# A change to a kernel

A Trainium2 kernel in raw Bass. Each change is traced through the code before it is run; then its result is given, and at the end why.

## The inputs

From the reference program:

~~~python
D_MODEL = 1024
BATCH = 1
SEQ = 512
DEPTH = 2
DEC_BATCH = 8
DEC_SEQ = 16
PAST_LEN = 256
CHUNK = 64
N_HEADS = 8
HEAD_DIM = 64
ATT_W = N_HEADS * HEAD_DIM
IDX_HEADS = 4
IDX_DIM = 64
TOPK_MAX = 256
CONV_W = 512
CONV_K = 3
D_FF = 2816
Q_BLOCK = 64
ROPE_THETA = 10000.0
EPS = 1e-6
NEG = -1e30
IDX_SCALE = (IDX_DIM ** -0.5) * (IDX_HEADS ** -0.5)
IN_SIZES = (ATT_W, ATT_W, ATT_W, IDX_HEADS * IDX_DIM, IDX_DIM, IDX_HEADS, CONV_W, CONV_W, CONV_W, 2 * D_MODEL)
W_IN_COLS = sum(IN_SIZES)
kernel_name = 'dsa_shortconv_macaron_stream_step'
_drawn_inputs = setup_inputs
def setup_inputs(seed: int = 0) -> dict:
    key = jax.random.key(seed)
    ks = jax.random.split(key, 20)
    f = jnp.float32
    def w(k, shape, fan_in):
        return jax.random.normal(k, shape, f) * (fan_in ** -0.5)
    def gain(k, shape):
        return 1.0 + 0.01 * jax.random.normal(k, shape, f)
    return {
        'x_prompt': jax.random.normal(ks[0], (BATCH, SEQ, D_MODEL), f),
        'x_sample': jax.random.normal(ks[1], (DEC_BATCH, DEC_SEQ, D_MODEL), f),
        'cache_k': jax.random.normal(ks[2], (DEPTH, DEC_BATCH, PAST_LEN, N_HEADS, HEAD_DIM), f),
        'cache_v': jax.random.normal(ks[3], (DEPTH, DEC_BATCH, PAST_LEN, N_HEADS, HEAD_DIM), f),
        'cache_kidx': jax.random.normal(ks[4], (DEPTH, DEC_BATCH, PAST_LEN, IDX_DIM), f),
        'state_conv': jax.random.normal(ks[5], (DEPTH, DEC_BATCH, CONV_K - 1, CONV_W), f),
        'ffn1_norm': gain(ks[6], (DEPTH, D_MODEL)),
        'ffn1_up': w(ks[7], (DEPTH, D_MODEL, 2 * D_FF), D_MODEL),
        'ffn1_down': w(ks[8], (DEPTH, D_FF, D_MODEL), D_FF),
        'mix_norm': gain(ks[9], (DEPTH, D_MODEL)),
        'w_in': w(ks[10], (DEPTH, D_MODEL, W_IN_COLS), D_MODEL),
        'conv_w': w(ks[11], (DEPTH, CONV_K, CONV_W), CONV_K),
        'w_branch': w(ks[12], (DEPTH, ATT_W + CONV_W, D_MODEL), ATT_W),
        'w_out': w(ks[13], (DEPTH, D_MODEL, D_MODEL), D_MODEL),
        'ffn2_norm': gain(ks[14], (DEPTH, D_MODEL)),
        'ffn2_up': w(ks[15], (DEPTH, D_MODEL, 2 * D_FF), D_MODEL),
        'ffn2_down': w(ks[16], (DEPTH, D_FF, D_MODEL), D_FF),
        'final_norm': gain(ks[17], (D_MODEL,)),
    }
def setup_inputs(seed=0):
    import zlib
    import numpy as np
    out = dict(_drawn_inputs(seed))
    spreads = {}
    factors = {'ffn1_norm': 4.025,
     'ffn2_norm': 51.784,
     'final_norm': 188.797,
     'mix_norm': 3.648,
     'cache_k': 3.185,
     'cache_v': 4.357}
    for name, (base, spread) in spreads.items():
        noise = np.random.default_rng([zlib.crc32(name.encode()), seed]).standard_normal(out[name].shape)
        drawn = base * np.exp(spread * noise) if base else spread * noise
        out[name] = __import__('jax').numpy.asarray(drawn.astype(out[name].dtype))
    for name, factor in factors.items():
        out[name] = (out[name] * factor).astype(out[name].dtype)
    return out
~~~

## The kernel

This version passes the check below. Parts that the changes do not touch are left out, as marked.

~~~python
from contextlib import ExitStack
import numpy as np
import concourse.bass as bass
from concourse import mybir
D_MODEL, SEQ, DEPTH, STREAMS, NEW, PAST = 1024, 512, 2, 8, 16, 256
HEADS, HD, ATT_W = 8, 64, 512
IDX_HEADS, CONV_W, D_FF = 4, 512, 2816
EPS = 1e-6
TOP_PROMPT = min(256, SEQ // 4)
TOP_STREAM = min(256, (PAST + NEW) // 4)
P = 128
T = SEQ + STREAMS * NEW
HALF = T // 2
KB = D_MODEL // P
TT = T // P
FB = D_FF // P
GROUPS = [8, 7, 7]
# ... lines 18 to 30 stand in the diff
NEG = -1e30
TAKEN = -3.0e38
MASK = -float(2 ** 100)
IDX_UNITS = [(t, h) for t in (3, 2, 1) for h in range(IDX_HEADS)] + [(4, h) for h in range(IDX_HEADS)]
IDX_COLS = {1: 2 * P, 2: 3 * P, 3: 4 * P, 4: PAST + P}
# ... lines 36 to 39 left out
for _b in range(STREAMS):
    ATT_UNITS.append(("stream", _b, 0))
    ATT_UNITS += [("prompt", (4 * _b + i) // HEADS, (4 * _b + i) % HEADS) for i in range(4)]
NU = len(ATT_UNITS)
GROUP_OF, _g = [], -1
for _kind, _, _h in ATT_UNITS:
    _g += 1 if _kind == "stream" or _h % 2 == 0 else 0
# ... lines 47 to 54 stand in the diff
    PIECES[_i * (NU + 1) // (LATE_CONV * KB)].append(divmod(_i, KB))
F = mybir.dt.float32
R = mybir.dt.float32r
B16 = mybir.dt.bfloat16
ALU = mybir.AluOpType
ACT = mybir.ActivationFunctionType
AX = mybir.AxisListType.X
def build(nc, wts, x_in, gains_in, cos_in, sin_in, ident_in, bmask_in, convw_in, state_in,
          kcache_in, vcache_in, kidx_in, y_out, k_out, v_out, ki_out, conv_out):
    ctx = ExitStack()
    with ctx:
        spot = [(nc.sbuf_base + 31) // 32 * 32]
        def at(name, shape, dt, offset):
            return nc.alloc_sbuf_tensor_at(name, shape, dt, offset=offset)
# ... lines 69 to 73 left out
        x, _ = new("x", [P, KB, T])
        h_hi, _ = new("h_hi", [P, KB, T], R)
        h_lo, _ = new("h_lo", [P, KB, T], R)
        g_hi, _ = new("g_hi", [P, KB, T], R)
        g_lo, _ = new("g_lo", [P, KB, T], R)
        w_raw, _ = new("w_raw", [P, 2, KB * P])
        w_hi, _ = new("w_hi", [P, 2, KB * P], R)
        w_lo, _ = new("w_lo", [P, 2, KB * P], R)
        m_hi, mix_at = new("m_hi", [P, KB, T], R)
        m_lo, _ = new("m_lo", [P, KB, T], R)
        part = 4 * T
        qT = at("qT", [P, AB, T], F, mix_at)
        kT = at("kT", [P, AB, T], F, mix_at + 4 * part)
        qiT = at("qiT", [P, 2, T], F, mix_at + 8 * part)
        kiT = at("kiT", [P, T], F, mix_at + 10 * part)
        v_sb = at("v_sb", [P, TT, ATT_W], F, mix_at + 11 * part)
        masks = at("masks", [P, 10 * P], B16, mix_at + 15 * part)
        cos_t, _ = new("cos_t", [P, T])
        sin_t, _ = new("sin_t", [P, T])
        r, _ = new("r", [P, T])
        sq, sq_at = new("sq", [P, T])
# ... lines 95 to 100 stand in the diff
        qi_diag = at("qi_diag", [P, 2, 4, P], F, cache_at + 12 * KB * P)
        assert 4 * 9 * P + 4 * SLOTS <= 8 * KB * P
        tmp, _ = new("tmp", [P, 3, T])
        prob, prob_at = new("prob", [P, 2, 4 * P])
        bmask_f = at("bmask_f", [P, P], F, prob_at)
        prob3 = at("prob3", [P, 4 * P], F, mix_at + 10 * part)
        pT = at("pT", [P, 2, 4 * P], F, mix_at + 8 * part)
        probs = [prob[:, 0, :], prob[:, 1, :], prob3[:, :]]
        s_mask, _ = new("s_mask", [P, IDX_COLS[4]], B16)
        bmask, _ = new("bmask", [P, P], B16)
        ident, _ = new("ident", [P, P])
        ident_b, _ = new("ident_b", [P, P], B16)
        spread, _ = new("spread", [P, 2, HEADS, NEW], B16)
        ones, _ = new("ones", [P, 1])
        gains, _ = new("gains", [P, (3 * DEPTH + 1) * KB])
        gain, _ = new("gain", [P, KB])
        convw, _ = new("convw", [P, CB, 3])
        state, _ = new("state", [P, CB, STREAMS, 2])
        tails, _ = new("tails", [P, CB, 2 + 2 * STREAMS])
        top8, _ = new("top8", [P, 4, 8])
        wi, _ = new("wi", [P, TT, IDX_HEADS])
        r_tok, _ = new("r_tok", [P, TT])
        neg_max, _ = new("neg_max", [P, 4])
        total, _ = new("total", [P, 4])
        inv, _ = new("inv", [P, 4])
        waited, _ = new("waited", [P, 1])
        lin = [ctx.enter_context(nc.psum_tensor(f"lin{i}", [P, 2, 512], F)) for i in range(2)]
# ... lines 128 to 133 stand in the diff
        def res(slot):
            return lin[slot][:, :, 0:HALF]
        def flat(slot):
            return lin[slot][:, :, :].rearrange("p a n -> p (a n)")
        class Signal:
            def __init__(self, name, per_layer, ahead=0):
                self.sem = ctx.enter_context(nc.semaphore(name))
                self.per_layer, self.ahead = per_layer, ahead
            def count(self, L, k):
                return L * self.per_layer + (k + self.ahead)
# ... lines 144 to 148 left out
        lo_ready = Signal("lo_ready", TILES)
        tile_done = Signal("tile_done", TILES)
        evacuated = Signal("evacuated", RESULTS, 2)
# ... lines 152 to 158 left out
        h_hi_done = Signal("h_hi_done", 3 * KB, KB)
        h_ready = Signal("h_ready", 3 * KB, KB)
        sum_done = Signal("sum_done", 3, 1)
        mean_done = Signal("mean_done", 3, 1)
# ... lines 163 to 173 stand in the diff
        idx_products = Signal("idx_products", 16)
        relu_done = Signal("relu_done", 16)
        idx_added = Signal("idx_added", 16)
        scores_ready = Signal("scores_ready", 1)
# ... lines 178 to 195 left out
        pv_done = Signal("pv_done", NU)
# ... lines 197 to 202 left out
        m_ready = Signal("m_ready", KB)
# ... lines 204 to 212 left out
        def _(sp):
            for s in range(2):
                sp.dma_start(w_raw[:, s, :], wts[s]).then_inc(raw_in[s], 16)
            with sp.Fori(0, ALL_TILES // 2) as i:
                for s in range(2):
                    sp.wait_ge(lo_ready.sem, 2 * i + (s + 1))
                    sp.dma_start(w_raw[:, s, :], wts[2 * i + (s + 2)]).then_inc(raw_in[s], 16)
        @block.gpsimd
        def _(pool):
            with pool.Fori(0, ALL_TILES // 2 + 1) as i:
                for s in range(2):
                    pool.wait_ge(hi_ready.sem, 2 * i + (s + 1))
                    nc.gpsimd.tensor_tensor(w_lo[:, s, :], w_raw[:, s, :], w_hi[:, s, :].bitcast(F),
                                            ALU.subtract).then_inc(lo_ready.sem, 1)
        @block.tensor
        def _(pe):
            def passes(out, s, c, rhs_hi, rhs_lo, first, last):
                whi, wlo = w_hi[:, s, c * P:(c + 1) * P], w_lo[:, s, c * P:(c + 1) * P]
                for n, (w, a) in enumerate(((whi, rhs_hi), (whi, rhs_lo), (wlo, rhs_hi))):
                    for half in range(2):
# ... lines 233 to 245 stand in the diff
                pe.wait_ge(evacuated.sem, evacuated.count(L, m - 1))
                pe.wait_ge(lo_ready.sem, lo_ready.count(L, n + 1))
                for c in range(KB):
                    if c == KB - 1:
                        sum_squares(L, p)
# ... lines 251 to 264 stand in the diff
                for half in range(2):
                    ins = nc.tensor.matmul(bank[:, 2 + half, 0:HALF], ones[:, 0:1].to_broadcast([P, P]),
                                           acc[:, half * HALF:(half + 1) * HALF], start=True, stop=True)
                ins.then_inc(sum_done.sem, 1)
# ... lines 269 to 288 left out
            def idx_unit(L, u):
                t, h = IDX_UNITS[u]
                out = bank[:, u % 4, :]
                lane = slice(64 * (h % 2), 64 * (h % 2) + 64)
                if u >= 4:
                    pe.wait_ge(relu_done.sem, relu_done.count(L, u - 3))
                if t < 4:
                    ins = nc.tensor.matmul(out[:, 0:IDX_COLS[t]], qiT[lane, h // 2, t * P:(t + 1) * P],
                                           kiT[lane, 0:IDX_COLS[t]], start=True, stop=True)
                else:
                    pe.wait_ge(qi_placed.sem, qi_placed.count(L, h + 1))
                    for pair in range(4):
                        nc.tensor.matmul(out[:, 0:PAST], qi_diag[:, h % 2, pair, :], ki_cache[:, pair, :],
                                         start=pair == 0, stop=pair == 3)
                    ins = nc.tensor.matmul(out[:, PAST:PAST + P], qiT[lane, h // 2, SEQ:T], kiT[lane, SEQ:T],
                                           start=True, stop=True)
                ins.then_inc(idx_products.sem, 1)
# ... lines 306 to 340 left out
            def weigh(L, u):
# ... lines 342 to 355 left out
                else:
                    lane = slice(64 * (h % 2), 64 * (h % 2) + 64)
                    for b in range(nb):
                        ins = nc.tensor.matmul(out[lane, 0:P], v_sb[:, b, h * HD:(h + 1) * HD],
                                               pT[:, u % 2, b * P:(b + 1) * P], start=b == 0, stop=b == nb - 1)
                ins.then_inc(pv_done.sem, 1)
            pe.wait_ge(ones_set, 1)
            with pe.Fori(0, DEPTH) as L:
# ... lines 364 to 401 stand in the diff
                pe.wait_ge(masks_ready.sem, masks_ready.count(L, 1))
                pe.wait_ge(evacuated.sem, evacuated.count(L, m))
                for step in range(NU + 3):
                    if step < NU:
                        logits(L, step)
                    for tile, c in PIECES[step]:
                        n, m = CONV_AT + EARLY_CONV + tile, CONV_RES + EARLY_CONV + tile
                        if c == 0:
                            pe.wait_ge(evacuated.sem, evacuated.count(L, m))
                            pe.wait_ge(lo_ready.sem, lo_ready.count(L, n + 1))
                        ins = passes(res(0), n % 2, c, h_hi[:, c, :], h_lo[:, c, :], c == 0, c == KB - 1)
                        if c == KB - 1:
                            ins.then_inc(tile_done.sem, 1)
# ... lines 415 to 418 left out
                with pe.Fori(0, KB // 2) as jj:
                    pe.wait_ge(o_kept.sem, o_kept.count(L, NG))
                    pe.wait_ge(evacuated.sem, evacuated.count(L, GATE_RES))
                    for j2 in range(2):
                        for s in range(2):
                            pe.wait_ge(evacuated.sem, evacuated.count(L, GATE_RES - 1 + 2 * j2 + s + 4 * jj))
                            ring = (3 * j2 + s) % 2
                            pe.wait_ge(lo_ready.sem, lo_ready.count(L, GATE_AT + 1 + 3 * j2 + s + 6 * jj))
                            for c in range(KB):
                                ins = passes(res(s), ring, c, h_hi[:, c, :], h_lo[:, c, :], c == 0, c == KB - 1)
                            ins.then_inc(tile_done.sem, 1)
                        ring = (3 * j2 + 2) % 2
                        pe.wait_ge(o_att_lo.sem, o_att_lo.count(L, AB))
                        pe.wait_ge(lo_ready.sem, lo_ready.count(L, GATE_AT + 3 + 3 * j2 + 6 * jj))
                        pe.wait_ge(mixed.sem, mixed.count(L, 3 * j2 + 6 * jj))
                        for part_ in range(2):
                            for c in range(AB):
                                b = part_ * AB + c
                                ins = passes(bank[:, 2 * part_:2 * part_ + 2, 0:HALF], ring, b,
# ... lines 438 to 446 stand in the diff
        def _(act):
            def split(L, k, i=0, step=2):
                s = k % 2
                act.wait_ge(tile_done.sem, L * TILES + (k - 1) + (step * i))
                act.wait_ge(raw_in[s], L * (8 * TILES) + 16 * (k // 2 + 1) + (8 * step) * i)
                nc.scalar.activation(w_hi[:, s, :], w_raw[:, s, :], ACT.Copy).then_inc(hi_ready.sem, 1)
# ... lines 453 to 457 left out
            def root(L, p):
                act.wait_ge(mean_done.sem, mean_done.count(L, p))
                nc.scalar.activation(tmp[:, 1, :], tmp[:, 0, :], ACT.Sqrt).then_inc(root_done.sem, 1)
            def closing(L, n0, m0, p):
                for j in range(KB):
                    split(L, n0 + j + 2)
                    def arrived():
                        if j:
                            act.wait_ge(acc_done.sem, acc_done.count(L, (p - 1) * KB + j))
                        act.wait_ge(evacuated.sem, evacuated.count(L, m0 + j + 1))
                    norm_block(j, arrived)
                root(L, p)
            def ffn(L, f, n0, m0):
                done = 0
                for g, nb in enumerate(GROUPS):
                    with act.Fori(0, nb) as i:
                        split(L, n0 + 2, i)
                        act.wait_ge(evacuated.sem, evacuated.count(L, m0 + 1 + 2 * i))
                        nc.scalar.activation(tmp[:, 1, :], tmp[:, 0, :], ACT.Silu).then_inc(silu_done.sem, 1)
                        split(L, n0 + 3, i)
                        act.wait_ge(evacuated.sem, evacuated.count(L, m0 + 2 + 2 * i))
                        nc.scalar.activation(g_hi[:, i, :], tmp[:, 2, :], ACT.Copy).then_inc(g_hi_done.sem, 1)
# ... lines 480 to 493 left out
            def place_qi(L, h):
                if h >= 2:
                    act.wait_ge(idx_products.sem, idx_products.count(L, 12 + h - 1))
                src = qiT[64 * (h % 2):64 * (h % 2) + 64, h // 2, SEQ:T].rearrange(
                    "p (pair par t) -> p pair par t", pair=4, par=2)
                for par in range(2):
                    dst = qi_diag[64 * par:64 * par + 64, h % 2, :, :].rearrange(
                        "p pair n -> p (pair n)")
                    dst = diagonal(dst, 16 * par, P + 2 * NEW, 4)
                    ins = nc.scalar.activation(dst, src[:, :, par, :], ACT.Copy)
                ins.then_inc(qi_placed.sem, 1)
            def load_cache(L, b):
                act.dma_start(caches[:, b % 2, 0, :], kcache_in[L, b]).then_inc(cache_in[b % 2].sem, 16)
                act.dma_start(caches[:, b % 2, 1, :], vcache_in[L, b]).then_inc(cache_in[b % 2].sem, 16)
            def place_q(L, b):
                if b >= 2:
                    act.wait_ge(logits_done.sem, logits_done.count(L, 5 * (b - 2) + 1))
                for par in range(2):
                    dst = q_diag[64 * par:64 * par + 64, b % 2, :, :].rearrange("p c n -> p (c n)")
                    dst = diagonal(dst, 16 * par, P + 2 * NEW, AB)
                    src = qT[64 * par:64 * par + 64, :, SEQ + NEW * b:SEQ + NEW * (b + 1)]
                    nc.scalar.activation(dst, src, ACT.Copy)
                nc.scalar.activation(spread[:, b % 2, :, :],
                                     ident_b[:, NEW * b:NEW * (b + 1)].unsqueeze(1).to_broadcast([P, HEADS, NEW]),
                                     ACT.Copy).then_inc(q_placed.sem, 1)
# ... lines 519 to 526 left out
            def take_turned(L, u):
                n = unit_columns(u)
                if u >= 2:
                    act.wait_ge(pv_done.sem, pv_done.count(L, u - 1))
                act.wait_ge(turned.sem, turned.count(L, u + 1))
                nc.scalar.activation(pT[:, u % 2, 0:n], turn_bank[:, 0:n], ACT.Copy).then_inc(pT_done.sem, 1)
# ... lines 533 to 535 left out
            for dst, src in ((ident[:, :], ident_in), (cos_t[:, :], cos_in), (sin_t[:, :], sin_in),
                             (bmask_f[:, :], bmask_in)):
                act.dma_start(dst, src).then_inc(consts_in, 16)
            for s in range(2):
                act.wait_ge(raw_in[s], 16)
                nc.scalar.activation(w_hi[:, s, :], w_raw[:, s, :], ACT.Copy).then_inc(hi_ready.sem, 1)
# ... lines 542 to 549 left out
            with act.Fori(0, DEPTH) as L:
                ffn(L, 0, FFN1_AT, 0)
                act.dma_start(convw[:, :, :], convw_in[L]).then_inc(layer_in.sem, 16)
                act.dma_start(state[:, :, :, :], state_in[L]).then_inc(layer_in.sem, 16)
                act.dma_start(ki_cache[:, :, :], kidx_in[L]).then_inc(layer_in.sem, 16)
                n = MIX_AT
                m = MIX_RES
                turns = 0
# ... lines 558 to 567 stand in the diff
                    ct, what = divmod(n - CONV_AT, 3)
                    if what == 1:
                        act.wait_ge(evacuated.sem, evacuated.count(L, m + 1))
                        nc.scalar.activation(tails[:, ct, 0:2], tmp[:, 1, SEQ - 2:SEQ], ACT.Copy)
                        nc.scalar.activation(
                            tails[:, ct, 2:].rearrange("p (b t) -> p b t", t=2),
                            tmp[:, 1, SEQ:T].rearrange("p (b t) -> p b t", t=NEW)[:, :, NEW - 2:NEW],
                            ACT.Copy).then_inc(tails_kept.sem, 1)
# ... lines 576 to 602 stand in the diff
                load_cache(L, 1)
                act.wait_ge(stored.sem, stored.count(L, 16))
                act.dma_start(k_out[L], kT[:, :, :]).then_inc(stored.sem, 16)
                act.dma_start(v_out[L], v_sb[:, :, :]).then_inc(stored.sem, 16)
                place_q(L, 0)
                for step in range(NU + 3):
                    if step < NU:
                        kind, b, _ = ATT_UNITS[step]
                        exps(L, step)
                        if kind == "stream" and b + 1 < STREAMS:
# ... lines 613 to 621 stand in the diff
                            conv_result(CONV_AT + EARLY_CONV + tile, CONV_RES + EARLY_CONV + tile)
                act.wait_ge(tails_kept.sem, tails_kept.count(L, CB))
                act.dma_start(conv_out[L], tails[:, :, :]).then_inc(tails_stored.sem, 16)
                act.wait_ge(o_kept.sem, o_kept.count(L, NG))
                for c in range(AB):
                    nc.scalar.activation(g_hi[:, c, :], qT[:, c, :], ACT.Copy).then_inc(o_att_hi.sem, 1)
                act.wait_ge(stored.sem, stored.count(L, 48))
                with act.Fori(0, KB // 2) as jj:
                    for j2 in range(2):
                        for s in range(2):
                            split(L, GATE_AT + 3 * j2 + s + 2, jj, 6)
                            act.wait_ge(evacuated.sem, evacuated.count(L, GATE_RES + 1 + 2 * j2 + s + 4 * jj))
                            nc.scalar.activation(tmp[:, s, :], tmp[:, s, :], ACT.Sigmoid).then_inc(gate_done.sem, 1)
                        split(L, GATE_AT + 3 * j2 + 4, jj, 6)
                        act.wait_ge(mixed.sem, mixed.count(L, 3 * j2 + 3 + 6 * jj))
                        nc.scalar.activation(m_hi[:, 2 * jj + j2, :], tmp[:, 2, :], ACT.Copy).then_inc(m_hi_done.sem, 1)
# ... lines 638 to 640 left out
            for j in range(KB):
                act.wait_ge(y_scaled, j + 1)
                act.dma_start(y_out[:, j * T:(j + 1) * T], x[:, j, :]).then_inc(y_stored, 16)
            act.wait_ge(y_stored, 16 * KB)
        @block.vector
        def _(dve):
            def leave(L, n, m, s, out, scaled_by, factor=None):
                dve.wait_ge(tile_done.sem, tile_done.count(L, n + 1))
# ... lines 649 to 653 left out
                ins.then_inc(evacuated.sem, 1)
# ... lines 655 to 689 left out
            def ffn(L, f, n0, m0):
                done = 0
                for g, nb in enumerate(GROUPS):
# ... lines 693 to 705 left out
                    if g < len(GROUPS) - 1:
                        with dve.Fori(0, KB // 2) as i:
                            for s in range(2):
                                dve.wait_ge(tile_done.sem, tile_done.count(L, n0 + s + 1 + 2 * i))
                                xb = x[:, 2 * i + s, :]
                                nc.vector.scalar_tensor_tensor(out=halves(xb), in0=res(s), scalar=0.5,
                                                               in1=halves(xb), op0=ALU.mult,
                                                               op1=ALU.add).then_inc(evacuated.sem, 1)
# ... lines 714 to 721 left out
            def add_head(L, u):
                t, h = IDX_UNITS[u]
                dve.wait_ge(relu_done.sem, relu_done.count(L, u + 1))
                part_ = prob[:, u % 2, 0:IDX_COLS[t]]
# ... lines 726 to 733 left out
            def choose_round(L, k):
                tiles = [t for t in (3, 2, 1, 4) if k < ROUNDS[t]]
                whole = {t: s_scores[:, :] if t == 4 else scores_of(t) for t in tiles}
                if k:
                    dve.wait_ge(top_taken.sem, top_taken.count(L, k))
                else:
                    dve.wait_ge(scores_ready.sem, scores_ready.count(L, 1))
                nc.vector.memset(waited[:, :], 0.0)
                for t in tiles:
                    ins = nc.vector.max(top8[:, t - 1, :], whole[t])
                ins.then_inc(top_found.sem, 1)
                dve.wait_ge(top_found.sem, top_found.count(L, k + 1))
                nc.vector.memset(waited[:, :], 0.0)
                for t in tiles:
                    ins = nc.vector.match_replace(whole[t], top8[:, t - 1, :], whole[t], TAKEN)
                ins.then_inc(top_taken.sem, 1)
            def masks_from_scores(L):
                dve.wait_ge(top_taken.sem, top_taken.count(L, NROUNDS))
                for t in (1, 2, 3):
                    at_ = t * (t + 1) * P // 2
                    nc.vector.tensor_scalar(masks[:, at_:at_ + IDX_COLS[t]], scores_of(t), -2e38, MASK,
                                            ALU.is_gt, ALU.mult)
                nc.vector.tensor_scalar(s_mask[:, :], scores_of(4), -2e38, MASK, ALU.is_gt,
                                        ALU.mult).then_inc(masks_ready.sem, 1)
                nc.vector.memset(q_diag[:, :, :, :], 0.0).then_inc(q_diag_cleared.sem, 1)
# ... lines 759 to 766 stand in the diff
            def convolve(L, ct):
                u, y = tmp[:, 1, :], tmp[:, 2, :]
                us = u[:, SEQ:T].rearrange("p (b t) -> p b t", t=NEW)
                ys = y[:, SEQ:T].rearrange("p (b t) -> p b t", t=NEW)
                w = [convw[:, ct, i:i + 1] for i in range(3)]
                st = state[:, ct, :, :]
                nc.vector.tensor_scalar(y, u, w[2], None, ALU.mult).then_inc(conv_step.sem, 1)
# ... lines 774 to 781 left out
                nc.vector.tensor_tensor(y, y, r[:, :], ALU.mult).then_inc(conv_step.sem, 1)
                dve.wait_ge(conv_step.sem, conv_step.count(L, 8 * ct + 8))
            def row_max(L, u):
                dve.wait_ge(logits_done.sem, logits_done.count(L, u + 1))
                nc.vector.tensor_reduce(out=neg_max[:, u % 3:u % 3 + 1], in_=logit_banks[u % 3][:, 0:unit_columns(u)],
                                        axis=AX, op=ALU.max, negate=True).then_inc(max_done.sem, 1)
            def normalise(L, u):
# ... lines 789 to 792 left out
                nc.vector.tensor_scalar(p_, p_, inv[:, u % 3:u % 3 + 1], None, ALU.mult).then_inc(prob_done.sem, 1)
            def keep_out(L, u):
                kind, a, h = ATT_UNITS[u]
                g = GROUP_OF[u]
                dve.wait_ge(pv_done.sem, pv_done.count(L, u + 1))
# ... lines 798 to 806 left out
            nc.vector.memset(ones[:, :], 1.0).then_inc(evacuated.sem, 1)
            nc.vector.memset(inv[:, :], 1.0).then_inc(evacuated.sem, 1)
            nc.vector.memset(neg_max[:, :], 0.0).then_inc(mixed.sem, 1)
            dve.wait_ge(evacuated.sem, 2)
# ... lines 811 to 819 left out
            nc.vector.tensor_copy(ident_b[:, :], ident[:, :]).then_inc(ident_in_place, 1)
            reciprocal_root(0, 0)
            with dve.Fori(0, DEPTH) as L:
# ... lines 823 to 825 left out
                nc.vector.memset(s_scores[:, PAST + P:SLOTS], -TAKEN).then_inc(diag_cleared.sem, 1)
                dve.wait_ge(diag_cleared.sem, diag_cleared.count(L, 1))
                nc.vector.memset(masks[0:64, 64:P], MASK)
                n, m = MIX_AT, MIX_RES
# ... lines 830 to 881 stand in the diff
                        if ct:
                            dve.wait_ge(o_conv_lo.sem, o_conv_lo.count(L, ct))
                        leave(L, n, m, s, tmp[:, 0, :], r[:, :])
                        dve.wait_ge(evacuated.sem, evacuated.count(L, m + 1))
                        nc.vector.tensor_tensor(tmp[:, 0, :], tmp[:, 0, :], r[:, :], ALU.mult).then_inc(cx_scaled.sem, 1)
                    elif what == 1:
                        if ct:
                            dve.wait_ge(tails_kept.sem, tails_kept.count(L, ct))
                        dve.wait_ge(tile_done.sem, tile_done.count(L, n + 1))
                        dve.wait_ge(cx_scaled.sem, cx_scaled.count(L, ct + 1))
                        nc.vector.tensor_tensor(halves(tmp[:, 1, :]), res(s), halves(tmp[:, 0, :]),
                                                ALU.mult).then_inc(evacuated.sem, 1)
                        dve.wait_ge(evacuated.sem, evacuated.count(L, m + 1))
                        convolve(L, ct)
                    else:
                        leave(L, n, m, s, tmp[:, 0, :], tmp[:, 2, :])
                        dve.wait_ge(o_conv_hi.sem, o_conv_hi.count(L, ct + 1))
# ... lines 899 to 905 stand in the diff
                        k += 1
                    if k == NROUNDS:
                        k += 1
                        masks_from_scores(L)
                for step in range(NU + 4):
                    if step < NU:
# ... lines 912 to 923 left out
                with dve.Fori(0, KB // 2) as jj:
                    for j2 in range(2):
# ... lines 926 to 928 left out
                        dve.wait_ge(tile_done.sem, tile_done.count(L, GATE_AT + 3 * j2 + 3 + 6 * jj))
                        nc.vector.tensor_tensor(halves(tmp[:, 0, :]), bank[:, 0:2, 0:HALF], halves(tmp[:, 0, :]),
                                                ALU.mult).then_inc(mixed.sem, 1)
                        nc.vector.tensor_tensor(halves(tmp[:, 1, :]), bank[:, 2:4, 0:HALF], halves(tmp[:, 1, :]),
                                                ALU.mult).then_inc(mixed.sem, 1)
                        dve.wait_ge(mixed.sem, mixed.count(L, 3 * j2 + 2 + 6 * jj))
                        nc.vector.tensor_tensor(tmp[:, 2, :], tmp[:, 0, :], tmp[:, 1, :], ALU.add).then_inc(mixed.sem, 1)
                        dve.wait_ge(m_hi_done.sem, m_hi_done.count(L, j2 + 1 + 2 * jj))
                        nc.vector.tensor_tensor(m_lo[:, 2 * jj + j2, :], tmp[:, 2, :],
                                                m_hi[:, 2 * jj + j2, :].bitcast(F), ALU.subtract).then_inc(m_ready.sem, 1)
# ... lines 939 to 941 left out
            for j in range(KB):
                nc.vector.scalar_tensor_tensor(out=x[:, j, :], in0=x[:, j, :], scalar=gain[:, j:j + 1], in1=r[:, :],
                                               op0=ALU.mult, op1=ALU.mult).then_inc(y_scaled, 1)
def unit_columns(u):
    kind, a, _ = ATT_UNITS[u]
# ... lines 947 to 949 left out
def kernel(x_prompt, x_sample, cache_k, cache_v, cache_kidx, state_conv, ffn1_norm, ffn1_up, ffn1_down,
# ... lines 951 to 959 left out
    def blocks(w):
# ... lines 961 to 963 left out
    def put(w):
        nonlocal n
        b = blocks(w)
        wts[n, :, :b.shape[1]] = b
        n += 1
    def put_ffn(up, down):
        f0 = 0
        for nb in GROUPS:
# ... lines 972 to 974 left out
            for j in range(KB):
                put(down[f0 * P:(f0 + nb) * P, j * P:(j + 1) * P])
            f0 += nb
    for L in range(DEPTH):
        put_ffn(a["ffn1_up"][L], a["ffn1_down"][L])
        sizes = (ATT_W, ATT_W, ATT_W, 256, 64, IDX_HEADS, CONV_W, CONV_W, CONV_W, D_MODEL, D_MODEL)
        q, k, v, qi, ki, w_idx, cb, cc, cx, ga, gb = np.split(a["w_in"][L], np.cumsum(sizes)[:-1], axis=1)
# ... lines 982 to 992 stand in the diff
            put(cols(cb, j))
        for j in range(KB):
            put(cols(ga, j))
            put(cols(gb, j))
            put(cols(a["w_branch"][L], j))
# ... lines 998 to 1003 left out
    for L in range(DEPTH):
        norms += [a["ffn1_norm"][L], a["mix_norm"][L], a["ffn2_norm"][L]]
    norms.append(a["final_norm"])
    half = HD // 2
# ... lines 1008 to 1036 left out
        args.append(nc.dram_tensor(name, v_.shape, F, kind="ExternalInput").ap())
    for name, shape in outs.items():
        args.append(nc.dram_tensor(name, shape, F, kind="ExternalOutput").ap())
# ... lines 1040 to 1052 left out
~~~

## The check

Each version is built for the chip and then run in the instruction-level simulator with its race detector on. The run must end, and the outputs must be finite and agree with the reference within bounds. A version can fail by a data race, a semaphore race, a deadlock, NaN or inf, wrong values, a read of memory that it has not written, or a refusal by the build. The simulator fills memory that was never written with NaN and refuses most reads of bytes that still belong to an earlier tile.

## Change 1, to the kernel above

~~~diff
--- before.py
+++ after.py
@@ -18,13 +18,15 @@
 AB = ATT_W // P
 CB = CONV_W // P
 FFN_TILES = 2 * FB + KB * len(GROUPS)
-PROJ = 2 + 1 + 1 + AB + AB + AB + 3 * CB
+Q_AT, K_AT, V_AT = 3, 3 + AB + 1, 3 + 2 * AB + 1
+PROJ = V_AT + KB // 2 + 3 * CB
+PROJ_RES = 3 + 2 * AB + 3 + 3 * CB
 MIX_TILES = PROJ + 3 * KB + KB
 FFN1_AT, MIX_AT, FFN2_AT = 0, FFN_TILES, FFN_TILES + MIX_TILES
 GATE_AT = MIX_AT + PROJ
 OUT_AT = GATE_AT + 3 * KB
 TILES = 2 * FFN_TILES + MIX_TILES
-MIX_RES, GATE_RES = FFN_TILES, FFN_TILES + PROJ
+MIX_RES, GATE_RES = FFN_TILES, FFN_TILES + PROJ_RES
 OUT_RES, FFN2_RES = GATE_RES + 2 * KB, GATE_RES + 3 * KB
 RESULTS = FFN2_RES + FFN_TILES
 ALL_TILES = DEPTH * TILES
@@ -47,8 +49,10 @@
     GROUP_OF.append(_g)
 LAST_OF = [u for u in range(NU) if u == NU - 1 or GROUP_OF[u + 1] != GROUP_OF[u]]
 NG = len(LAST_OF)
-CONV_AT, CONV_RES = MIX_AT + 4 + 3 * AB, MIX_RES + 4 + 3 * AB
+CONV_AT, CONV_RES = GATE_AT - 3 * CB, GATE_RES - 3 * CB
+assert TILES % 2 == RESULTS % 2 == MIX_AT % 2 == MIX_RES % 2 == CONV_AT % 2 == CONV_RES % 2 == 0
 EARLY_CONV = 6
+BEFORE_V = 6
 LATE_CONV = 3 * CB - EARLY_CONV
 PIECES = [[] for _ in range(NU + 3)]
 for _i in range(LATE_CONV * KB):
@@ -95,6 +99,7 @@
         acc, _ = new("acc", [P, T])
         q_diag = at("q_diag", [P, 2, AB, P], F, sq_at)
         caches, cache_at = new("caches", [P, 2, 2, KB * P])
+        wiT = at("wiT", [P, T], F, cache_at)
         scores = at("scores", [P, 9 * P], F, cache_at)
         s_scores = at("s_scores", [P, SLOTS], F, cache_at + 4 * 9 * P)
         ki_cache = at("ki_cache", [P, 4, PAST], F, cache_at + 8 * KB * P)
@@ -128,6 +133,7 @@
         bank = ctx.enter_context(nc.psum_tensor("bank", [P, 4, 512], F))
         logit_banks = [bank[:, 0, :], bank[:, 1, :], lin[1][:, 1, :]]
         turn_bank = bank[:, 2, :]
+        value_banks = [lin[1][:, 0, :]] + [bank[:, i, :] for i in range(4)]
         out_banks = [bank[:, 3, :], lin[1][:, 0, :]]
         def halves(ap):
             return ap.rearrange("p (a n) -> p a n", a=2)
@@ -163,11 +169,11 @@
         root_done = Signal("root_done", 3, 1)
         newton = Signal("newton", 15, 5)
         turned_r = Signal("turned_r", 1)
-        r_tok_done = Signal("r_tok_done", 1)
+        r_tok_done = Signal("r_tok_done", 2)
+        wi_copied = Signal("wi_copied", 1)
         swapped = Signal("swapped", 11)
         sin_done = Signal("sin_done", 11)
         roped = Signal("roped", 11)
-        wi_done = Signal("wi_done", 1)
         layer_in = Signal("layer_in", 48)
         diag_cleared = Signal("diag_cleared", 1)
         qi_placed = Signal("qi_placed", IDX_HEADS)
@@ -233,13 +239,16 @@
                         ins = nc.tensor.matmul(out[:, half, :], w, a[:, half * HALF:(half + 1) * HALF],
                                                start=first and n == 0, stop=last and n == 2)
                 return ins
-            def linear(L, n, m, s, hi, lo, blocks=KB, before_last=None):
+            def linear(L, n, m, s, hi, lo, blocks=KB, before_last=None, out=None, after_block=None):
+                out = res(s) if out is None else out
                 pe.wait_ge(evacuated.sem, evacuated.count(L, m - 1))
                 pe.wait_ge(lo_ready.sem, lo_ready.count(L, n + 1))
                 for c in range(blocks):
                     if before_last and c == blocks - 1:
                         before_last()
-                    ins = passes(res(s), s, c, hi[:, c, :], lo[:, c, :], c == 0, c == blocks - 1)
+                    ins = passes(out, s, c, hi[:, c, :], lo[:, c, :], c == 0, c == blocks - 1)
+                    if after_block:
+                        after_block()
                 ins.then_inc(tile_done.sem, 1)
             def first_linear(L, n, m, p):
                 s = n % 2
@@ -251,14 +260,16 @@
                     pe.wait_ge(h_ready.sem, h_ready.count(L, (p - 1) * KB + c + 1))
                     ins = passes(res(m % 2), s, c, h_hi[:, c, :], h_lo[:, c, :], c == 0, c == KB - 1)
                 ins.then_inc(tile_done.sem, 1)
-            def token_major(L, n, s, slot, width, out):
-                for t in range(TT):
-                    for c in range(KB):
-                        w = [z[:, s, c * width:(c + 1) * width] for z in (w_hi, w_lo)]
-                        tok = [z[:, c, t * P:(t + 1) * P] for z in (h_hi, h_lo)]
+            def value_tile(L, j):
+                n = MIX_AT + V_AT + j
+                pe.wait_ge(lo_ready.sem, lo_ready.count(L, n + 1))
+                for c in range(2):
+                    w = [z[:, n % 2, c * ATT_W:(c + 1) * ATT_W] for z in (w_hi, w_lo)]
+                    for t in range(TT):
+                        tok = [z[:, 2 * j + c, t * P:(t + 1) * P] for z in (h_hi, h_lo)]
                         for i, (a, b) in enumerate(((0, 0), (0, 1), (1, 0))):
-                            ins = nc.tensor.matmul(out(t), tok[a], w[b], start=c == 0 and i == 0,
-                                                   stop=c == KB - 1 and i == 2)
+                            ins = nc.tensor.matmul(value_banks[t], tok[a], w[b], start=j == c == i == 0,
+                                                   stop=2 * j + c == KB - 1 and i == 2)
                 ins.then_inc(tile_done.sem, 1)
             def sum_squares(L, p):
                 pe.wait_ge(acc_done.sem, acc_done.count(L, p * KB))
@@ -364,38 +375,46 @@
                 ffn(L, 0, FFN1_AT, 0)
                 first_linear(L, MIX_AT, MIX_RES, 1)
                 n, m = MIX_AT + 1, MIX_RES + 1
-                def proj():
+                units = iter(range(len(IDX_UNITS)))
+                def proj(after_block=None):
                     nonlocal n, m
-                    linear(L, n, m, n % 2, h_hi, h_lo)
+                    linear(L, n, m, n % 2, h_hi, h_lo, out=res(m % 2), after_block=after_block)
                     n, m = n + 1, m + 1
+                def next_unit():
+                    idx_unit(L, next(units))
                 proj()
                 proj()
+                pe.wait_ge(evacuated.sem, evacuated.count(L, m - 1))
+                for part_ in range(2):
+                    pe.wait_ge(lo_ready.sem, lo_ready.count(L, n + 1))
+                    for c in range(KB // 2):
+                        b = KB // 2 * part_ + c
+                        ins = passes(res(m % 2), n % 2, c, h_hi[:, b, :], h_lo[:, b, :], b == 0, b == KB - 1)
+                    ins.then_inc(tile_done.sem, 1)
+                    n += 1
+                m += 1
                 pe.wait_ge(newton.sem, newton.count(L, 5))
                 for t in range(TT):
-                    ins = nc.tensor.matmul(bank[:, 1, t:t + 1], r[0:1, t * P:(t + 1) * P], ones[0:1, 0:1],
-                                           start=True, stop=True)
+                    nc.tensor.matmul(bank[:, 1, t:t + 1], r[0:1, t * P:(t + 1) * P], ones[0:1, 0:1],
+                                     start=True, stop=True)
+                pe.wait_ge(wi_copied.sem, wi_copied.count(L, 1))
+                for t in range(TT):
+                    ins = nc.tensor.transpose(bank[:, 1, 8 + IDX_HEADS * t:8 + IDX_HEADS * (t + 1)],
+                                              wiT[64:64 + IDX_HEADS, t * P:(t + 1) * P],
+                                              ident[64:64 + IDX_HEADS, 64:64 + IDX_HEADS])
                 ins.then_inc(turned_r.sem, 1)
+                pe.wait_ge(roped.sem, roped.count(L, 3))
+                pe.wait_ge(r_tok_done.sem, r_tok_done.count(L, 2))
+                proj(next_unit)
+                pe.wait_ge(layer_in.sem, layer_in.count(L, 48))
+                proj(next_unit)
+                for _ in range(1 + AB):
+                    proj()
+                pe.wait_ge(relu_done.sem, relu_done.count(L, len(IDX_UNITS)))
                 pe.wait_ge(evacuated.sem, evacuated.count(L, m - 1))
-                pe.wait_ge(lo_ready.sem, lo_ready.count(L, n + 1))
-                token_major(L, n, n % 2, n % 2, IDX_HEADS,
-                            lambda t: flat(1)[:, t * IDX_HEADS:(t + 1) * IDX_HEADS])
-                n, m = n + 1, m + 1
-                proj()
-                pe.wait_ge(roped.sem, roped.count(L, 3))
-                pe.wait_ge(r_tok_done.sem, r_tok_done.count(L, 1))
-                for u in range(8):
-                    idx_unit(L, u)
-                proj()
-                pe.wait_ge(layer_in.sem, layer_in.count(L, 48))
-                for u in range(8, 16):
-                    idx_unit(L, u)
-                for _ in range(2 + AB):
-                    proj()
-                for j in range(AB):
-                    pe.wait_ge(evacuated.sem, evacuated.count(L, m - 1))
-                    pe.wait_ge(lo_ready.sem, lo_ready.count(L, n + 1))
-                    token_major(L, n, n % 2, n % 2, P, lambda t: flat(n % 2)[:, t * P:(t + 1) * P])
-                    n, m = n + 1, m + 1
+                for j in range(KB // 2):
+                    value_tile(L, j)
+                n, m = n + KB // 2, m + 3
                 for _ in range(EARLY_CONV):
                     proj()
                 pe.wait_ge(ident_in_place, 1)
@@ -438,9 +457,12 @@
                                              g_hi[:, b, :], g_lo[:, b, :], c == 0, c == AB - 1)
                         ins.then_inc(tile_done.sem, 1)
                 with pe.Fori(0, KB // 2) as i:
-                    pe.wait_ge(m_ready.sem, m_ready.count(L, KB))
+                    pe.wait_ge(m_ready.sem, m_ready.count(L, KB - 1))
+                    def last_sum():
+                        pe.wait_ge(m_ready.sem, m_ready.count(L, KB))
                     for s in range(2):
-                        linear(L, OUT_AT + s + 2 * i, OUT_RES + s + 2 * i, s, m_hi, m_lo)
+                        linear(L, OUT_AT + s + 2 * i, OUT_RES + s + 2 * i, s, m_hi, m_lo,
+                               before_last=last_sum if s == 0 else None)
                 ffn(L, 1, FFN2_AT, FFN2_RES)
             sum_squares(DEPTH, 0)
         @block.scalar
@@ -558,10 +580,15 @@
                 def swap_halves():
                     nonlocal turns
                     act.wait_ge(evacuated.sem, evacuated.count(L, m + 1))
+                    ki = turns == 2
                     for quarter in range(4):
                         to = 32 * (quarter ^ 1)
-                        ins = nc.scalar.activation(tmp[to:to + 32, 1, :], tmp[32 * quarter:32 * quarter + 32, 0, :],
-                                                   ACT.Copy)
+                        src = tmp[32 * (quarter % 2 if ki else quarter):, 0, :][0:32, :]
+                        ins = nc.scalar.activation(tmp[to:to + 32, 1, :], src, ACT.Copy)
+                    if ki:
+                        nc.scalar.activation(wiT[64:64 + IDX_HEADS, :], tmp[64:64 + IDX_HEADS, 0, :],
+                                             ACT.Copy).then_inc(wi_copied.sem, 1)
+                        ins = nc.scalar.activation(tmp[64:P, 2, :], tmp[0:64, 0, :], ACT.Copy)
                     ins.then_inc(swapped.sem, 1)
                     turns += 1
                 def conv_result(n, m):
@@ -576,27 +603,33 @@
                     if what == 2:
                         act.wait_ge(evacuated.sem, evacuated.count(L, m + 1))
                         nc.scalar.activation(g_hi[:, AB + ct, :], tmp[:, 0, :], ACT.Copy).then_inc(o_conv_hi.sem, 1)
-                for what in ["rope"] * 3 + ["wi"] + ["rope"] * (2 * AB) + ["v"] * AB + ["conv"] * EARLY_CONV:
-                    split(L, n + 2)
-                    if what == "rope":
-                        swap_halves()
-                    if n == MIX_AT + 4:
+                def turn_of(n):
+                    if n == MIX_AT + Q_AT + 2:
                         for u in range(8):
                             relu(L, u)
-                    if n == MIX_AT + 5:
+                    if n == MIX_AT + Q_AT + 3:
                         act.wait_ge(diag_cleared.sem, diag_cleared.count(L, 1))
+                        place_qi(L, 0)
+                        place_qi(L, 1)
                         for u in range(8, 12):
                             relu(L, u)
-                        place_qi(L, 0)
-                        place_qi(L, 1)
                         for h in range(IDX_HEADS):
                             relu(L, 12 + h)
                             if h + 2 < IDX_HEADS:
                                 place_qi(L, h + 2)
                         act.dma_start(ki_out[L], kiT[0:64, :]).then_inc(stored.sem, 16)
+                for what in (["rope"] * 3 + ["half", "rope"] + ["rope"] * (2 * AB - 1) + ["v"] * (KB // 2)
+                             + ["conv"] * EARLY_CONV):
+                    turn_of(n)
+                    split(L, n + 2)
+                    if what == "rope":
+                        swap_halves()
                     if what == "conv":
                         conv_result(n, m)
-                    n, m = n + 1, m + 1
+                    n += 1
+                    m += {"rope": 1, "conv": 1, "half": 0, "v": 0}[what]
+                    if n == MIX_AT + V_AT + KB // 2:
+                        m += 3
                 act.wait_ge(masks_ready.sem, masks_ready.count(L, 1))
                 load_cache(L, 0)
                 act.wait_ge(q_diag_cleared.sem, q_diag_cleared.count(L, 1))
@@ -613,9 +646,9 @@
                             place_q(L, b + 1)
                     if 0 <= step - 2 < NU:
                         take_turned(L, step - 2)
-                    if step % 5 == 4 and 1 <= step // 5 < STREAMS - 1:
-                        act.wait_ge(pv_done.sem, pv_done.count(L, 5 * (step // 5 - 1) + 1))
-                        load_cache(L, step // 5 + 1)
+                    if step % 5 == 4 and step // 5 + 2 < STREAMS:
+                        act.wait_ge(pv_done.sem, pv_done.count(L, 5 * (step // 5) + 1))
+                        load_cache(L, step // 5 + 2)
                     for tile, c in PIECES[step]:
                         if c == KB - 1:
                             split(L, CONV_AT + EARLY_CONV + tile + 2)
@@ -759,8 +792,12 @@
             def rope_result(L, n, m, s, out, turns, factor=None):
                 leave(L, n, m, s, tmp[:, 0, :], r[:, :], factor)
                 dve.wait_ge(evacuated.sem, evacuated.count(L, m + 1))
-                nc.vector.tensor_tensor(out, tmp[:, 0, :], cos_t[:, :], ALU.mult)
+                ki = turns == 2
+                rows = slice(0, 64) if ki else slice(0, P)
+                nc.vector.tensor_tensor(out[rows, :], tmp[rows, 0, :], cos_t[rows, :], ALU.mult)
                 dve.wait_ge(swapped.sem, swapped.count(L, turns + 1))
+                if ki:
+                    nc.vector.tensor_tensor(out[64:P, :], tmp[64:P, 2, :], cos_t[64:P, :], ALU.mult)
                 nc.vector.tensor_tensor(tmp[:, 1, :], tmp[:, 1, :], sin_t[:, :], ALU.mult).then_inc(sin_done.sem, 1)
                 dve.wait_ge(sin_done.sem, sin_done.count(L, turns + 1))
                 nc.vector.tensor_tensor(out, out, tmp[:, 1, :], ALU.add).then_inc(roped.sem, 1)
@@ -830,52 +867,49 @@
                 turns = 0
                 def rope_next(out, factor=None):
                     nonlocal n, m, turns
-                    rope_result(L, n, m, n % 2, out, turns, factor)
+                    rope_result(L, n, m, m % 2, out, turns, factor)
                     n, m, turns = n + 1, m + 1, turns + 1
                 dve.wait_ge(newton.sem, newton.count(L, 5))
                 rope_next(qiT[:, 0, :])
                 rope_next(qiT[:, 1, :])
                 rope_next(kiT[:, :])
+                n += 1
+                rope_next(qT[:, 0, :], HD ** -0.5)
                 dve.wait_ge(turned_r.sem, turned_r.count(L, 1))
                 nc.vector.tensor_copy(r_tok[:, :], bank[:, 1, 0:TT]).then_inc(r_tok_done.sem, 1)
-                dve.wait_ge(r_tok_done.sem, r_tok_done.count(L, 1))
-                dve.wait_ge(tile_done.sem, tile_done.count(L, n + 1))
-                nc.vector.scalar_tensor_tensor(
-                    out=wi[:, :, :], in0=flat(1)[:, 0:TT * IDX_HEADS].rearrange("p (t h) -> p t h", t=TT),
-                    scalar=(64 ** -0.5) * (IDX_HEADS ** -0.5),
-                    in1=r_tok[:, :].unsqueeze(2).to_broadcast([P, TT, IDX_HEADS]),
-                    op0=ALU.mult, op1=ALU.mult).then_inc(evacuated.sem, 1)
-                n, m = n + 1, m + 1
-                rope_next(qT[:, 0, :], HD ** -0.5)
+                nc.vector.tensor_scalar(
+                    wi[:, :, :], bank[:, 1, 8:8 + TT * IDX_HEADS].rearrange("p (t h) -> p t h", t=TT),
+                    (64 ** -0.5) * (IDX_HEADS ** -0.5), None, ALU.mult).then_inc(r_tok_done.sem, 1)
+                dve.wait_ge(r_tok_done.sem, r_tok_done.count(L, 2))
                 for u in range(8):
                     add_head(L, u)
                 rope_next(qT[:, 1, :], HD ** -0.5)
                 for u in range(8, 16):
                     add_head(L, u)
+                rope_next(qT[:, 2, :], HD ** -0.5)
                 dve.wait_ge(idx_added.sem, idx_added.count(L, 16))
                 for t in (1, 2, 3):
                     nc.vector.memset(scores_of(t)[0:64, IDX_COLS[t] - 64:IDX_COLS[t]], NEG)
                 own = s_scores[:, PAST:PAST + P]
                 nc.vector.tensor_tensor(own, own, bmask[:, :], ALU.add).then_inc(scores_ready.sem, 1)
                 k = 0
-                for c in range(2, AB):
-                    rope_next(qT[:, c, :], HD ** -0.5)
-                    choose_round(L, k)
-                    k += 1
+                rope_next(qT[:, 3, :], HD ** -0.5)
+                choose_round(L, k)
+                k += 1
                 for c in range(AB):
                     rope_next(kT[:, c, :])
                     choose_round(L, k)
                     k += 1
-                for c in range(AB):
-                    dve.wait_ge(tile_done.sem, tile_done.count(L, n + 1))
-                    nc.vector.tensor_tensor(v_sb[:, :, c * P:(c + 1) * P],
-                                            flat(n % 2)[:, 0:TT * P].rearrange("p (t f) -> p t f", t=TT),
-                                            r_tok[:, :].unsqueeze(2).to_broadcast([P, TT, P]),
-                                            ALU.mult).then_inc(evacuated.sem, 1)
-                    n, m = n + 1, m + 1
-                    for _ in range(2):
-                        choose_round(L, k)
-                        k += 1
+                for _ in range(BEFORE_V):
+                    choose_round(L, k)
+                    k += 1
+                n += KB // 2
+                dve.wait_ge(tile_done.sem, tile_done.count(L, n))
+                for t in range(TT):
+                    ins = nc.vector.tensor_scalar(v_sb[:, t, :], value_banks[t], r_tok[:, t:t + 1], None, ALU.mult)
+                    if t in (0, 1, TT - 1):
+                        ins.then_inc(evacuated.sem, 1)
+                m += 3
                 def conv_result(n, m, s):
                     ct, what = divmod(n - CONV_AT, 3)
                     if what == 0:
@@ -899,7 +933,7 @@
                         nc.vector.tensor_tensor(g_lo[:, AB + ct, :], tmp[:, 0, :], g_hi[:, AB + ct, :].bitcast(F),
                                                 ALU.subtract).then_inc(o_conv_lo.sem, 1)
                 for _ in range(EARLY_CONV):
-                    conv_result(n, m, n % 2)
+                    conv_result(n, m, m % 2)
                     n, m = n + 1, m + 1
                     if k < NROUNDS:
                         choose_round(L, k)
@@ -982,11 +1016,15 @@
         cols = lambda w, j: w[:, j * P:(j + 1) * P]
         put(cols(qi, 0))
         put(cols(qi, 1))
-        put(np.concatenate([ki, ki], axis=1))
-        put(w_idx)
-        for w in (q, k, v):
-            for j in range(AB):
-                put(cols(w, j))
+        put(np.concatenate([ki, w_idx, np.zeros((D_MODEL, P - HD - IDX_HEADS), f32)], axis=1))
+        put(cols(q, 0)[:D_MODEL // 2])
+        put(cols(q, 0)[D_MODEL // 2:])
+        for j in range(1, AB):
+            put(cols(q, j))
+        for j in range(AB):
+            put(cols(k, j))
+        for j in range(KB // 2):
+            put(v[2 * j * P:2 * (j + 1) * P])
         for j in range(CB):
             put(cols(cx, j))
             put(cols(cc, j))
~~~

### Trace

**1. Inventory, in diff order.**
- Constants: tile and result counts now differ (`PROJ`, `PROJ_RES`), with new `CONV_AT`, `CONV_RES`, `BEFORE_V`.
- `wiT`: [P, T] at `cache_at`, over `scores`.
- `value_banks`: `lin[1][:,0]` and bank 0..3.
- Signals: `r_tok_done` 2 per layer, `wi_copied` added, `wi_done` removed.
- PE: `linear` gains `out` and `after_block`; `value_tile` replaces `token_major`; q0 becomes two half tiles; w_idx rides in the ki tile and is transposed; index units interleave with q1 and q2; the `m_ready` wait is split.
- ACT: ki variant of `swap_halves`, `turn_of`, earlier `load_cache`.
- DVE: ki branch in `rope_result`, new round order, v scaled once.
- Host: tile order.

**2. Counts.** FFN_TILES = 68. V_AT = 12, PROJ = 12+4+12 = 28, PROJ_RES = 3+8+3+12 = 26, MIX_TILES = 60, TILES = 196. GATE_RES = 94, OUT_RES = 110, FFN2_RES = 118, RESULTS = 186. CONV_AT = 84, CONV_RES = 82. The assert's six values are all even. The host puts qi0, qi1, ki+w_idx, q0a, q0b, q1..q3, k0..k3, v0..v3: 16 tiles, n = 68..83. Results are 68..78 for the rope outputs and 79..81 for v, so conv starts at 82. It agrees on PE (n=84, m=82), on ACT (rope advances m, half and v do not, then `m += 3` when n is 84), and on DVE (`n += 1` after ki, `n += KB // 2`, `m += 3`).

**3. Slots.** PE writes `res(m % 2)` and reads weights in slot `n % 2`; DVE reads `res(m % 2)`. q0: result 71, lin[1], weights 71 in slot 1, then 72 in slot 0. `b == 0` starts and `b == KB - 1` stops, so it is one accumulation over two tiles. DVE waits `tile_done.count(L, 73)`, after both. ACT `split(73)` waits for tile 71 and `split(74)` for tile 72. Consistent.

**4. ki and w_idx.** Is the second rope copy right when rows 64..67 hold w_idx? `leave` scales all of `tmp[:,0]` by r. Quarters 2 and 3 read partitions 0 and 32 and write 96 and 64, the swapped duplicate. `tmp[64:P, 2, :]` receives rows 0..63, and DVE multiplies it by cos after `swapped`. Both inputs of that DVE op start at partition 64, so the quadrants match. The next `leave` into `tmp[:,0]` follows the `swapped` wait, whose increment sits on the last ACT copy; the Trainium skill's TensorE page makes the ACT queue strict FIFO, and its w_idx copy precedes that increment. `tmp[:,2]` is next written by `convolve`, on DVE, later than DVE's read.

**5. `wiT` bytes.** 4·640 = 2560 bytes at `cache_at`; `s_scores` starts at 4608. Could `add_head` overwrite it before the transpose? DVE waits `turned_r`, incremented by the last transpose, before `add_head(0)`. PE waits `wi_copied` before reading. In layer 1 the earlier cache reads lie behind whole FFN phases that ACT waited through.

**6. Transpose operands.** `wiT[64:68, 128]` with `ident[64:68, 64:68]` gives [128, 4], fp32, both from partition 64. Is `ident` loaded? PE's `ident_in_place` wait comes later, but DVE issues the `ident_b` copy of `ident` before `reciprocal_root`, and PE has waited `newton.count(L,5)`, which follows. DVE's wait for the constants stands in lines 811 to 819, left out; the copy needs it. wi already carries r, and DVE applies only the constant, so r is applied once.

**7. Row tiles in bank 1.** The r matmuls use partition 0, the transposes partitions 64..67, all into `bank[:, 1]`. The PSUM page of the Trainium skill says different row tiles must not write one bank at the same time, with silent errors at 1 to 2 columns. `pe.wait_ge(wi_copied...)` lies between and waits for ACT, not for the matmuls. ACT's copy comes from ki and can be early or late. No line closes this as a silicon matter; whether the simulator sees two same-engine writes to disjoint columns as a conflict cannot be read from the code. Kept as a risk.

**8. Interleaved units.** Tile 73: unit c after block c. Unit 4 waits relu 0, unit 7 relu 3. ACT at n=73 runs relu 0..7 before `split(75)`, and tile 73's weights came from `split(73)` at n=71. DVE reaches `add_head` after q0's rope (tile 72 done) and `r_tok_done`. No cycle. Tile 74: unit 12 needs `place_qi(0)`, now first in `turn_of(74)`; unit 14 needs `place_qi(2)`, which waits 13 products. Unit 15 waits relu 12−1. ACT reaches n=74 after q1's swap, for which DVE needs only heads 0..7. Bank 1 is rewritten by unit 1 after `r_tok_done` 2. `tile_done` stays on the last `passes` matmul although `after_block` was emitted later.

**9. Values.** PE waits relu 16 (banks 0..3 free) and `count(L, 78)`: result 77 (k2, lin[1]) evacuated; k3 is in lin[0], untouched. Start is only at j=c=i=0, once per bank; stop at block 7. Five groups in five banks do not clear each other. DVE waits 84 tiles and scales by `r_tok`. Increments at t=0, 1, 4 are results 79..81. Conv 82 waits 81, lin[0] free since k3; conv 83 waits 82, past t=4.

**10. Selection rounds.** 1 + 4 + 6 = 11, then one per conv. With 16 rounds, as TOP_PROMPT = 128 suggests, the masks come at the fifth conv, before ACT and PE wait for `masks_ready`. NEG blocks are written after `idx_added` 16 and before round 0.

**11. `load_cache`.** Step 4 waits `pv_done` 1 and loads stream 2 into slot 0; step 29 waits 26 and loads stream 7. Unit 5s is that slot's only reader; weighing trails logits by three steps, so `exps(5s+4)` already lies past it. Six loads, as before (1..6 became 0..5).

**12. `m_ready`.** Blocks 0..6 need 7, block 7 waits 8 in `last_sum`; tile s=1 follows. DVE's last sum depends on the branch tile already issued, so nothing circles.

**13. Weighing.** Slots, counts and waits all close. The riskiest new access is the transposed w_idx in bank 1 through `wiT`; data order is closed by `wi_copied`, `turned_r` and `r_tok_done` 2. The row-tile overlap is a possible fault, not certain and unlikely to be seen. The forecast is a pass.

Verdict before the run: it passes the check (chance of passing: 77 in 100).

### Result

The version failed with a data race.

~~~text
PsumBankConflict: PSUM bank conflict (core 0): PE WRITE(bank) and the earlier PE WRITE(bank) both use PSUM bank 5, partitions 0-31, and nothing orders them: the earlier instruction is PE instruction #3369 and engine PE is only synchronized with PE instructions through #3316. PSUM collision: two Tensor Engine matmuls from different row tiles (stationary operands at SBUF partitions 0 and 64, tiling mode 32x128) write the same PSUM bank quadrant (partitions 0-127 and 0-127) without ordering. The PE array runs different row tiles of one tiling mode concurrently; on trn2 this is NRT error 1004 (PSUM_COLLISION) at 4 or more fp32 columns per matmul and silently wrong sums at 1-2 columns.
Prior Instruction I-1281 :  PE Matmult out=[dt.float32@bank_set+516:[[2048, 128], [1, 1]]] in=[dt.float32@ones_87_set:[[1, 1], [1, 1]], dt.float32@r_67_set+512:[[640, 1], [1, 128]]] start_tensor_calc=True stop_tensor_calc=True tile_size=(32, 128) tile_position=(0, 0) 
Current Instruction I-1285 :  PE Matmult wait:S[wi_copied]>=R[PE_tmp_1282] out=[dt.float32@bank_set+520:[[2048, 128], [1, 4]]] in=[dt.float32@ident_84_set+8256:[[128, 4], [1, 4]], dt.float32@wiT_72_set+40960:[[640, 4], [1, 128]]] start_tensor_calc=True stop_tensor_calc=True is_transpose=True tile_size=(32, 128) tile_position=(64, 0) 
~~~

## Trying a fix

Step 7 names the fault: the `r[0:1]` matmul (I-1281, `tile_position=(0, 0)`) and the `wiT[64:68]` transpose (I-1285, `tile_position=(64, 0)`) both write `bank[:, 1]`, PSUM bank 5. The transposes need another bank; `bank[:, 0]` stays idle until index unit 0.

~~~diff
--- before.py
+++ after.py
@@ -400,5 +400,5 @@
                 pe.wait_ge(wi_copied.sem, wi_copied.count(L, 1))
                 for t in range(TT):
-                    ins = nc.tensor.transpose(bank[:, 1, 8 + IDX_HEADS * t:8 + IDX_HEADS * (t + 1)],
+                    ins = nc.tensor.transpose(bank[:, 0, 8 + IDX_HEADS * t:8 + IDX_HEADS * (t + 1)],
                                               wiT[64:64 + IDX_HEADS, t * P:(t + 1) * P],
                                               ident[64:64 + IDX_HEADS, 64:64 + IDX_HEADS])
@@ -879,5 +879,5 @@
                 nc.vector.tensor_copy(r_tok[:, :], bank[:, 1, 0:TT]).then_inc(r_tok_done.sem, 1)
                 nc.vector.tensor_scalar(
-                    wi[:, :, :], bank[:, 1, 8:8 + TT * IDX_HEADS].rearrange("p (t h) -> p t h", t=TT),
+                    wi[:, :, :], bank[:, 0, 8:8 + TT * IDX_HEADS].rearrange("p (t h) -> p t h", t=TT),
                     (64 ** -0.5) * (IDX_HEADS ** -0.5), None, ALU.mult).then_inc(r_tok_done.sem, 1)
                 dve.wait_ge(r_tok_done.sem, r_tok_done.count(L, 2))
~~~

The two row tiles then write PSUM banks 5 and 4. DVE still reads both after `turned_r`, and units 0 and 1 rewrite them only after `r_tok_done` reaches 2, so no wait or count changes. Bank 4 was last used, like bank 5, in the previous layer's gate phase. The index units keep one lane per bank, because the bank follows the head. The remaining risk is a second fault, hidden so far, in the interleaving or the weights. Chance of passing: 86 in 100.

The patched version passed the check.

The run confirms that separate banks for the `r` matmuls and the transposes end the conflict, and that no second fault shows; the patched version was not run on a chip. The patch cures the fault and adds no wait. That `bank[:, 0]` was idle until unit 0, and last used in the gate phase, rests partly on left-out lines. "One lane per bank" is false for units 12 to 15: their `qi_diag` matmuls span all 128 partitions.

## Why change 1 failed

The PSUM page of the Trainium skill gives the deciding rule: different row tiles may not write one bank at the same time, and disjoint columns do not excuse it. Before the change `token_major` wrote `flat(1)`, and `idx_unit` reached bank 1 only after the `r_tok_done` wait. On a chip an overlap would do harm; the mix here, one column against four, was not run there.

The trace in hindsight. Step 7 reached the exact pair and the right rule, then left it "Kept as a risk", because whether the simulator counts disjoint columns "cannot be read from the code". The collision rule already goes by bank and quadrant, not by address, and the step itself had established that `pe.wait_ge(wi_copied...)` does not wait for the matmuls. With partitions 0 and 64 printed in the two operand slices and one `bank[:, 1]` in both outputs, only queue order was left, which does not order row tiles.

Step 13's "Slots, counts and waits all close" contradicts step 7. Its claim that `wi_copied`, `turned_r` and `r_tok_done` 2 close the data order covers data flow between engines, not the two PE writes. It also calls the overlap "a possible fault, not certain and unlikely to be seen" and forecasts a pass, although no line orders the two writes. The patched version leaves those waits as they are and passes with the bank alone changed.

To carry over. When a change adds a matmul or transpose with fewer than 128 contraction rows, compare its row tile, PSUM bank and output quadrants with the other TensorE writes. If the row tiles differ, the tiling mode is the same and a quadrant of one bank is shared, look for a wait, direct or through another engine, that follows the earlier write's completion, or an explicit drain, or count it as a race, even at disjoint columns.
